# A change to a kernel

A Trainium2 kernel in raw Bass. Each change is traced through the code before it is run; then its result is given, and at the end why.

## The inputs

From the reference program:

~~~python
D_MODEL = 2048
BATCH = 1
SEQ = 256
DEPTH = 1
BLOCK = 128
N_BRANCH = 4
BRANCH_W = D_MODEL // 4
A_HEADS = 4
A_HD = BRANCH_W // (2 * A_HEADS)
B_WIDTH = BRANCH_W
B_BLOCKS = 8
B_CONV = 4
B_C = 8.0
C_HEADS = 4
C_HD = BRANCH_W // C_HEADS
D_HEADS = 8
D_KV = 2
D_GROUP = D_HEADS // D_KV
D_HD = BRANCH_W // D_HEADS
WINDOW = 128
D_FF = -(-8 * D_MODEL // (3 * 256)) * 256
IN_SIZES = (
    2 * A_HEADS * A_HD, 2 * A_HEADS * A_HD, 2 * A_HEADS * A_HD,
    B_WIDTH, B_WIDTH,
    C_HEADS * C_HD, C_HEADS * C_HD, C_HEADS * C_HD, C_HEADS,
    D_HEADS * D_HD, D_KV * D_HD, D_KV * D_HD,
    N_BRANCH * D_MODEL,
)
IN_COLS = sum(IN_SIZES)
RMS_EPS = 1e-6
NEG_INF = -1e30
HEAD_DIM = 128
N_MEM = 256
GRID_W = 64
DIL_PAIRS = ((128, 1), (512, 4), (2048, 16))
A_HEADS_PER_GROUP = 2
A_HEADS_2 = A_HEADS_PER_GROUP * len(DIL_PAIRS)
A_BLOCK = 64
B_Q_HEADS = 6
B_KV_HEADS = 2
B_QBLOCK = 128
ROPE_THETA = 10000.0
N_BRANCH_2 = 3
REL_BUCKETS = 32
REL_MAX_DIST = 1024
def setup_inputs(seed=0):
    out = dict(first_inputs(seed))
    for name, value in second_inputs(seed + 1).items():
        if name != "x":
            out[name + "_2"] = value
    return out
def setup_inputs(seed=0):
    import zlib
    import numpy as np
    out = dict(_drawn_inputs(seed))
    spreads = {}
    factors = {'b_gate': 8.0,
     'diff_lk1': 3.684,
     'diff_lq2': 3.863,
     'diff_subln': 5.655,
     'lru_ba': 8.0,
     'lru_bx': 8.0,
     'swa_sinks': 8.0,
     'norm_ffn': 3.802,
     'g_mix_2': 5.373,
     'g_qa_2': 8.0,
     'g_ka_2': 8.0,
     'g_qb_2': 8.0,
     'g_kb_2': 8.0,
     'g_mem_2': 8.0,
     'g_qc_2': 8.0,
     'g_kc_2': 8.0,
     'g_ffn_2': 8.0}
    for name, (base, spread) in spreads.items():
        noise = np.random.default_rng([zlib.crc32(name.encode()), seed]).standard_normal(out[name].shape)
        drawn = base * np.exp(spread * noise) if base else spread * noise
        out[name] = jnp.asarray(drawn.astype(out[name].dtype))
    for name, factor in factors.items():
        out[name] = (out[name] * factor).astype(out[name].dtype)
    return out
~~~

## The kernel

This version passes the check below. Parts that the changes do not touch are left out, as marked.

~~~python
import math
from contextlib import ExitStack
import numpy as np
import concourse.bass as bass
from concourse import mybir
F32 = mybir.dt.float32
F32R = mybir.dt.float32r
BF16 = mybir.dt.bfloat16
ALU = mybir.AluOpType
ACT = mybir.ActivationFunctionType
AX = mybir.AxisListType.X
P = 128
SEQ = 256
D = 2048
KT = D // P
BW = 512
NB = D // BW
D_FF = 5632
FF_PARTS = (6, 5)
CHUNK_KT = 4
HALF_KT = 2
RAW_SLOTS, PART_SLOTS = 3, 4
AHEAD = 3
# ... lines 24 to 26 left out
KB = 1024
SPANS = ((0, P), (P, 3 * P))
class Block:
    def __init__(self, label, name, b, k0, kn, cols, left, frees=1):
        self.label, self.name, self.b, self.k0, self.kn, self.cols = label, name, b, k0, kn, cols
        self.left, self.frees = left, frees
def stream_plan():
    full = lambda label, name, b, left, **kw: Block(label, name, b, 0, KT, BW, left, **kw)
    plan = [full(f"keep{b}", "w_in", b, "u") for b in range(5)]
# ... lines 36 to 42 left out
    def ffn(mark, gate, up, down, left):
        blocks, block = [], 0
# ... lines 45 to 54 left out
    for n, (y, tiles) in enumerate((("y_cross", 4), ("y_gqa", 6), ("y_dil", 2))):
# ... lines 56 to 63 left out
        self.blocks = stream_plan()
        self.at = {b.label: i for i, b in enumerate(self.blocks)}
        self.chunks, self.halves, self.last_half = [], [], []
# ... lines 67 to 81 left out
class Lanes:
    def __init__(self):
        self.movers, self.tasks, self.made, self.took = [], [], {}, []
    def step(self):
        for lane in (self.movers, self.tasks):
            while lane:
                piece = lane[0]
                if piece[2] > 0:
                    piece[2] -= 1
                    piece[3] += 1
                    break
                try:
                    piece[2] = (next(piece[1]) or 1) - 1
                    piece[3] += 1
                    break
                except StopIteration:
                    lane.remove(piece)
                    self.took.append((piece[0], piece[3]))
    def active(self, name):
        return any(piece[0] == name for lane in (self.movers, self.tasks) for piece in lane)
    def finish(self, name):
        while self.active(name):
            self.step()
    def mover(self, name, part):
        self.movers.append([name, part, 0, 0])
    def task(self, name, part):
        self.tasks.append([name, part, 0, 0])
# ... lines 109 to 113 left out
    def until(self, left, k):
        while self.made.get((left, k), 0) < parts_of(left):
            assert self.movers or self.tasks, (left, k)
            self.step()
# ... lines 118 to 150 left out
ROTATE = Steps("lo_a", "lo_b", "lo", "hi_a", "hi_b", "hi")
HEAD_RUNS = {"kc": [("kc", 0, 0, 4)], "qc": [("qc", 0, 0, 4)], "qb": [("qb", 0, 0, 4)],
             "kb": [("qb", 4, 0, 2), ("kb", 0, 2, 4)], "a0": [("qa", 0, 0, 4)],
# ... lines 154 to 159 stand in the diff
    return 2 if left == "y_dil" else 1
def turn_steps(j, left):
    return 2 if j == NB - 1 and left in ("m", "m2", "v", "v2") else 4
def walk(plan, lanes, stream, evacuate, part):
    def mover(name, *args):
        lanes.mover(name, part(name.split(":")[0], *args))
    def task(name, *args):
        lanes.task(name, part(name.split(":")[0], *args))
# ... lines 168 to 186 left out
    def residual(blocks, kind, left=None, gain=None):
# ... lines 188 to 194 left out
    def ffn(mark, left, gain):
        block = 0
        for half, n in enumerate(FF_PARTS):
            for j in range(n):
                gate, up = plan[f"{mark}gate{block + j}"], plan[f"{mark}up{block + j}"]
                stream(gate)
                if j:
                    lanes.finish(f"hidden_move:{mark}{half}{j - 1}")
                evacuate("ffn_gate", gate, mark, block + j)
                stream(up)
                evacuate("ffn_up", up, gate, mark, block + j)
                mover(f"hidden_move:{mark}{half}{j}", up, f"{mark}hidden{half}", j, block + j)
            last = half == len(FF_PARTS) - 1
# ... lines 208 to 217 stand in the diff
            stream(plan["keep_misc"])
# ... lines 219 to 226 stand in the diff
            task("lru")
        if b == 5:
            task("win")
    task("fox")
    mixing("", 4, ("lru", "diff", "win", "fox"))
    residual([f"out{j}" for j in range(NB)], "out", "v", 1)
    soon("ffn_rows:f1", "f1", at=1)
    task("memory")
# ... lines 235 to 260 left out
class Memory:
    def __init__(self, nc, ctx):
        self.nc = nc
        self.at = (nc.sbuf_base + 31) // 32 * 32
        x, raw = self.region(16 * KB), self.region(RAW_SLOTS * 8 * KB)
        hi, lo = self.region(PART_SLOTS * 4 * KB), self.region(PART_SLOTS * 4 * KB)
        u, r, q = self.region(32 * KB), self.region(48 * KB), self.region(48 * KB)
        spot = self.spot
        self.resid = spot("resid", x, 0, [2, D])
        self.raw = spot("raw", raw, 0, [RAW_SLOTS, CHUNK_KT * BW])
        self.w_hi = spot("w_hi", hi, 0, [PART_SLOTS, HALF_KT * BW], F32R)
        self.w_lo = spot("w_lo", lo, 0, [PART_SLOTS, HALF_KT * BW], F32R)
        self.ident, self.diag_mask = self.small("ident", [P]), self.small("diag_mask", [P])
        self.ones, self.junk = self.small("ones", [SEQ]), self.small("junk", [BW], BF16)
# ... lines 275 to 284 left out
        self.left = {}
        for name, base, kb, tiles in (("u", u, 0, KT), ("v", u, 0, KT), ("u2", u, 0, KT), ("v2", u, 0, KT),
                                      ("m", r, 0, KT), ("m2", r, 0, KT), ("f1hidden0", r, 0, 24),
                                      ("f1hidden1", r, 0, 24), ("f2hidden0", r, 0, 24), ("f2hidden1", r, 0, 24),
                                      ("mem", q, 8, KT), ("y_lru", q, 24, 4), ("y_diff", q, 32, 4),
                                      ("y_win", q, 40, 4), ("y_fox", r, 40, 4), ("y_cross", q, 36, 4),
                                      ("y_gqa", q, 24, 6), ("y_dil", q, 44, 2)):
# ... lines 292 to 301 left out
        self.keep = (self.lxT, self.lgT, self.aqT, self.akT, self.av, self.dqT, self.cqT, self.ckT, self.cv)
# ... lines 303 to 311 left out
        self.work, self.work2, self.xc = (spot("lru_work", q, 16, [4, SEQ]), spot("lru_work2", q, 20, [4, SEQ]),
                                          spot("xc", q, 24, [4, SEQ]))
        self.gate = [spot(f"gate{i}", q, 4 * i, [2, BW]) for i in range(2)]
        self.mixed = spot("mixed", q, 8, [2, D])
# ... lines 316 to 322 stand in the diff
        self.dest = {"qa": spot("qaT", r, 0, [6, SEQ]), "ka": spot("kaT", r, 6, [6, SEQ]),
                     "qb": spot("qbT", r, 18, [6, SEQ]), "kb": spot("kbT", r, 24, [2, SEQ]),
                     "qc": spot("qcT", r, 28, [4, SEQ]), "kc": spot("kcT", r, 32, [4, SEQ])}
# ... lines 326 to 353 left out
        self.bank = [ctx.enter_context(nc.psum_tensor(f"misc{i}", [P, BW], F32)) for i in range(4)]
# ... lines 355 to 357 left out
    def spot(self, name, base, kb, shape, dtype=F32):
        return self.nc.alloc_sbuf_tensor_at(name, [P, *shape], dtype, offset=base + int(kb * KB))
# ... lines 360 to 366 left out
    def stage_of(self, heads):
        return self.stage_m if heads == "kc" else self.stage[(HEADS.index(heads) + 1) % 2]
# ... lines 369 to 377 stand in the diff
    "x_squares", "q_scales", "keep_turned",
    "lru_dve", "lru_pe", "lru_act", "lam_landed", "diff_pe", "diff_dve", "diff_act", "diff_squares", "diff_root",
    "win_pe", "win_dve", "win_act", "fox_pe", "fox_dve", "fox_act", "sums_stored", "sums_landed",
    "bias_landed0", "bias_landed1", "gate_tanh", "mixed_added", "ffn_tanh", "ffn_scales", "v_squares", "u2_squares", "v2_squares",
    "mem_landed", "mem_squares", "gain12_done", "q_gain_done",
    "onehots_landed", "bias_rows_summed", "bias_rows_copied", "bias_rows_stored", "bias_spread",
# ... lines 384 to 390 stand in the diff
def columns_of(view, j):
    return view[:, j * BW:(j + 1) * BW]
def sync_program(e, m, s, plan, dram, out):
    def load_chunk(c):
        name, b, k, n, cols = plan.chunks[c]
        if c >= RAW_SLOTS:
            e.wait_ge(s["w_lo_done"], plan.last_half[c - RAW_SLOTS] + 1)
# ... lines 398 to 414 stand in the diff
        e.wait_ge(s["token0_done"], j + 1)
        e.dma_start(columns_of(out[0], j), columns_of(m.resid[:, 0, :], j)).then_inc(s["tokens_stored"], 16)
        e.wait_ge(s[f"acc_freed{b.slot}"], b.after)
        e.dma_start(columns_of(out[1], j), columns_of(m.resid[:, 1, :], j)).then_inc(s["tokens_stored"], 16)
    e.wait_ge(s["tokens_stored"], 16 * 2 * NB)
def pool_program(e, m, s, dram):
    scaled = [0]
    def inverse_root(o, squares, n, done):
        scaled[0] += 1
        e.tensor_scalar(o, squares, 1.0 / n, EPS, ALU.mult, ALU.add).then_inc(s["pool_scaled"], 1)
        e.wait_ge(s["pool_scaled"], scaled[0])
# ... lines 426 to 433 left out
    e.memset(m.ones[:, :], 1.0).then_inc(s["filled"], 1)
    e.memset(m.minus_half[:, :], -0.5).then_inc(s["filled"], 1)
    e.wait_ge(s["filled"], 2)
# ... lines 437 to 442 stand in the diff
                     ("table", m.table[0:32, :]),
                     ("lru_gate_w", m.gate_w[:, :, :])):
        e.dma_start(to, dram[name]).then_inc(s["consts_landed"], 16)
    e.dma_start(m.sink_rows[:, :], dram["sinks"].partition_broadcast(P)).then_inc(s["consts_landed"], 16)
    e.dma_start(m.lam_vec[:, :, :].rearrange("p a b -> p (a b)"), dram["lam_vectors"].partition_broadcast(P)).then_inc(
# ... lines 448 to 453 left out
    e.dma_start(dram["scratch_sums"], m.cfT[0:4, :]).then_inc(s["sums_stored"], 16)
    e.wait_ge(s["sums_stored"], 16)
    e.dma_start(m.sums_all[:, :, :].rearrange("p a b -> p (a b)"),
                dram["scratch_sums"].rearrange("a b -> (a b)").unsqueeze(0).partition_broadcast(P)).then_inc(
        s["sums_landed"], 16)
    row_root(1, m.row_scale["f1"][0])
    for j in range(NB):
        if j:
            e.wait_ge(s["mem_lo"], CHUNK_KT * j)
            e.wait_ge(s["mem_squares"], 2 * j)
        e.dma_start(m.memT[:, :, :], dram["memT"][:, CHUNK_KT * j:CHUNK_KT * (j + 1), :]).then_inc(s["mem_landed"], 16)
        for t in range(2):
            e.dma_start(m.mem_in[:, t, :], columns_of(dram["mem"][t], j)).then_inc(s["mem_landed"], 16)
    row_root(2, m.r_mem)
    def final_row(j):
        e.dma_start(m.final_row[j % 2][:, :],
                    dram["norm_final"][0:1, j * BW:(j + 1) * BW].partition_broadcast(P)).then_inc(
            s[f"final_row_landed{j % 2}"], 16)
    e.wait_ge(s["mem_lo"], KT)
    e.dma_start(m.onehots[0:33, :, :], dram["c_onehots"].rearrange("g p c -> p g c")).then_inc(s["onehots_landed"], 16)
    for g in range(3):
        e.wait_ge(s["bias_rows_copied"], g + 1)
        e.dma_start(dram["scratch_rows"][2 * g:2 * g + 2, :], m.bias_rows[0:2, :]).then_inc(s["bias_rows_stored"], 16)
        e.wait_ge(s["bias_rows_stored"], 16 * (g + 1))
        for h in (2 * g, 2 * g + 1):
            e.dma_start(dram["scratch_bias"][h], dram["scratch_rows"][h:h + 1, :].partition_broadcast(P)).then_inc(
# ... lines 480 to 484 left out
    e.dma_start(m.rope[:, :, :, :], dram["c_rope"]).then_inc(s["rope_landed"], 16)
    e.dma_start(m.head_gain_rows[:, :, :].rearrange("p a b -> p (a b)"),
                dram["head_gain_rows"].partition_broadcast(P)).then_inc(s["rope_landed"], 16)
# ... lines 488 to 496 left out
    for i in range(4):
        hh, qt = divmod(i, 2)
        if i >= 2:
            e.wait_ge(s["dil_pe"], DIL_PE("turn1", i - 2))
        for g in range(3):
            rows = dram["scratch_bias"][2 * g + hh]
# ... lines 503 to 505 left out
def tensor_program(e, m, s, plan):
    lanes = Lanes()
    ready, seen = {}, {}
    bank_free = [None] * 4
    turn = {"task": 0, "moved": 0}
    head_ready = {}
    def need(pair):
        sem, value = pair
        if seen.get(sem, 0) < value:
            seen[sem] = value
            e.wait_ge(s[sem], value)
    def freed(b):
        return (f"acc_freed{b.slot}", b.after)
    def task_bank():
        i = 2 + turn["task"] % 2
        turn["task"] += 1
        if bank_free[i]:
            need(bank_free[i])
        return i, m.bank[i]
    def matmul(o, w, x, start=True, stop=True):
        return e.matmul(o, w, x, start=start, stop=stop, skip_group_check=True)
    def transposes(o, tiles, done):
        need(("ident_landed", 16))
# ... lines 529 to 534 stand in the diff
        v = m.acc[b.slot]
# ... lines 536 to 547 stand in the diff
                for t in range(2):
                    o = v[:, t, 0:b.cols]
                    mm = matmul(o, tile(lhi, t), whi, first, last)
                    mm = matmul(o, tile(lhi, t), wlo, False, last)
                    mm = matmul(o, tile(llo, t), whi, False, last)
            mm.then_inc(s["half_read"], 1)
            lanes.step()
    def evacuate(kind, b, *more):
        pass
    def moved(left, j):
        yield turn_steps(j, left)
        turn["moved"] += 1
        tiles = range(4 * j, 4 * j + 4)
        lanes.wrote(left, tiles)
# ... lines 562 to 578 stand in the diff
        yield 1 + 4 + 3 + 16 + 1
        for n in range(4):
            i, bank = task_bank()
            need(("consts_landed", 16 * 10))
            need(("lru_dve", LRU_DVE("conv33")))
# ... lines 584 to 593 left out
    def paired_scores(o, q, k, done):
        for qt, (a, b) in enumerate(SPANS):
            for n in range(2):
                rows = slice(64 * n, 64 * n + 64)
                mm = matmul(o[n][:, a:b], q[rows, qt * P:(qt + 1) * P], k[rows, 0:b - a], qt == 0)
        mm.then_inc(s[done], 1)
    def banded_scores(o, q, k, done):
        for qt, (a, b) in enumerate(SPANS):
            mm = matmul(o[:, a:b], q[:, qt * P:(qt + 1) * P], k[:, 0:b - a], qt == 0)
        mm.then_inc(s[done], 1)
# ... lines 604 to 607 left out
    def diff():
# ... lines 609 to 636 left out
    def win():
        i, bank = task_bank()
# ... lines 639 to 642 left out
        for j in range(4):
# ... lines 644 to 658 left out
            for kv in range(2):
                rows = slice(64 * kv, 64 * kv + 64)
                mm = banded_av(bank[rows, :], m.dv, m.probT[kv], rows)
# ... lines 662 to 665 left out
    def fox():
        i, bank = task_bank()
# ... lines 668 to 693 left out
    def gate_tanh(b, q):
# ... lines 695 to 729 left out
        yield 12 if name in ("qb", "kb") else 7
        for kind, _, _, _ in HEAD_RUNS[name]:
            head_ready[kind] = ("heads_done", HEADS.index(name) + 1)
    def dense(name, n_heads, group, norms):
# ... lines 734 to 739 left out
        for h in range(n_heads):
# ... lines 741 to 745 left out
            for qt in range(2):
                mm = matmul(bank[:, qt * SEQ:(qt + 1) * SEQ], m.dest[kind][:, h, qt * P:(qt + 1) * P],
                            m.dest[keys][:, kv, :], qt == 0)
            mm.then_inc(s[f"{name}_pe"], 1)
# ... lines 750 to 766 left out
    def dil():
# ... lines 768 to 770 left out
        for n in range(4):
            hh, qt = divmod(n, 2)
            for g in range(3):
# ... lines 774 to 776 left out
                matmul(bank[:, 0:SEQ], m.dest["qa"][:, 2 * g + hh, qt * P:(qt + 1) * P],
                       m.dest["ka"][:, 2 * g + hh, :]).then_inc(s["dil_pe"], 1)
# ... lines 779 to 785 left out
                transposes(bank, [tile(flat, 3 * half + a) for a in range(3)], "dil_pe")
# ... lines 787 to 791 left out
            need(freed(plan["in2_4"]))
            for a in range(6):
                g, st = divmod(a, 2)
                mm = matmul(bank[:, 0:P], m.va[:, st, (2 * g + hh) * P:(2 * g + hh + 1) * P],
                            m.probdT[n % 2][:, g, st, :], a == 0, a == 5)
            mm.then_inc(s["dil_pe"], 1)
            yield
# ... lines 799 to 805 stand in the diff
    walk(plan, lanes, stream, evacuate, lambda name, *args: work[name](*args))
    return lanes.took
def scalar_program(e, m, s, plan, dram):
    lanes = Lanes()
    turn = {"moved": 0, "split": 0, "junk": None, "head_squares": 0}
    def activate(o, a, func, **kw):
        return e.activation(o, a, func, **kw)
    def scaled(o, a, scale):
        return e.activation(o, a, ACT.Copy, scale=scale)
    def square_sum(a, o, done, value):
        if turn["junk"]:
            e.wait_ge(s[turn["junk"][0]], turn["junk"][1])
# ... lines 818 to 829 stand in the diff
            e.activation(m.w_hi[:, n % PART_SLOTS, 0:HALF_KT * cols],
                         m.raw[:, c % RAW_SLOTS, o * cols:(o + HALF_KT) * cols], ACT.Copy).then_inc(s["w_hi_done"], 1)
            turn["split"] += 1
    def bias_in(b, q):
        assert not lanes.active("lru")
# ... lines 835 to 853 left out
    def evacuate(kind, b, *more):
        v = m.acc[b.slot]
        freed = s[f"acc_freed{b.slot}"]
        if kind == "keep":
            n = more[0]
            to, scale = m.keep[n], {2: m.r_q64, 5: m.r_q64, 6: m.r_q128}.get(n, m.r_mix)
            e.wait_ge(s["half_read"], b.done)
# ... lines 861 to 869 left out
            scaled(to[:, 1, :], v[:, 1, :], scale[:, 1:2]).then_inc(freed, 1)
        elif kind == "keep_misc":
            e.wait_ge(s["half_read"], b.done)
            e.wait_ge(s["filled"], 4)
# ... lines 874 to 879 left out
        elif kind == "scaled_gate":
            q = more[0]
            e.wait_ge(s["half_read"], b.done)
# ... lines 883 to 892 left out
        elif kind == "ffn_gate":
            mark, i = more
            half_r = m.row_scale[mark][1]
            e.wait_ge(s["half_read"], b.done)
            if i == 0:
                e.wait_ge(s["ffn_scales"], 2 if mark == "f1" else 4)
            e.wait_ge(s["moved_lo"], turn["moved"])
# ... lines 900 to 902 left out
        elif kind == "heads":
            name = more[0]
            row_scale = m.r_mem if name == "mem0" else m.r12
            e.wait_ge(s["half_read"], b.done)
# ... lines 907 to 914 left out
        elif kind == "values":
# ... lines 916 to 919 left out
            e.wait_ge(s["half_read"], b.done)
# ... lines 921 to 924 left out
    def moved(left, j, turned, gain=None):
        yield turn_steps(j, left)
        turn["moved"] += 1
        hi = m.left[left][0]
        e.wait_ge(s["moved_turned"], turn["moved"])
        if gain is None:
            i = activate(hi[:, 4 * j:4 * j + 4, :], turned[:, :, :], ACT.Copy)
        else:
            for k in range(4 * j, 4 * j + 4):
                i = scaled(hi[:, k, :], turned[:, k - 4 * j, :], m.gain(gain, k))
        i.then_inc(s["moved_hi"], 1)
        lanes.wrote(left, range(4 * j, 4 * j + 4))
        yield
# ... lines 938 to 967 stand in the diff
        yield 1 + 4 + 3 + 16 + 1
        for n in range(4):
# ... lines 970 to 980 left out
        activate(m.work[:, :, :], m.decay[:, :, :], ACT.Exp).then_inc(s["lru_act"], 1)
# ... lines 982 to 988 left out
        activate(m.work[:, :, :], m.work[:, :, :], ACT.Sqrt).then_inc(s["lru_act"], 1)
# ... lines 990 to 994 left out
        activate(m.left["y_lru"][0][:, :, :], m.work[:, :, :], ACT.Copy).then_inc(s["lru_act"], 1)
# ... lines 996 to 1005 left out
    def diff():
        for h in range(4):
# ... lines 1008 to 1021 left out
            scaled(m.y_tok[h % 2][:, :, :], bank[:, 0:SEQ].rearrange("p (a b) -> p a b", a=2), 1.0).then_inc(
# ... lines 1023 to 1026 left out
            scaled(m.left["y_diff"][0][:, h, :], bank[:, 0:SEQ], m.diff_cols[:, 0:1]).then_inc(s["diff_act"], 1)
            lanes.wrote("y_diff", [h])
            yield
    def win():
# ... lines 1031 to 1055 left out
    def fox():
# ... lines 1057 to 1077 left out
    def gate_tanh(b, q):
# ... lines 1079 to 1131 left out
    def heads(name, b):
# ... lines 1133 to 1138 left out
        if name == "kc":
            e.wait_ge(s["q_gain_done"], 1)
            e.wait_ge(s["consts_landed"], 16 * 10)
# ... lines 1142 to 1150 left out
    def dense(name, n_heads, group, norms):
# ... lines 1152 to 1154 left out
        for h in range(n_heads):
# ... lines 1156 to 1171 left out
            e.wait_ge(s[f"{name}_pe"], DENSE_PE("turn", h))
            scaled(pT[:, :, :], bank[:, :].rearrange("p (a b) -> p a b", a=2), 1.0).then_inc(s[f"{name}_act"], 1)
# ... lines 1174 to 1177 left out
            activate(m.left[f"y_{name}"][0][:, h, :], bank[:, 0:SEQ], ACT.Copy).then_inc(s[f"{name}_act"], 1)
            lanes.wrote(f"y_{name}", [h])
            yield
    def dil():
# ... lines 1182 to 1184 left out
        for n in range(4):
# ... lines 1186 to 1193 left out
            e.wait_ge(s["dil_dve"], DIL_DVE("max", n))
            activate(flat, flat, ACT.Exp, bias=stat[:, 0:1], accum_out=stat[:, 2:3]).then_inc(s["dil_act"], 1)
            yield 3
            for half in range(2):
                bank = task_bank()
                e.wait_ge(s["dil_pe"], DIL_PE(f"turn{half}", n))
                scaled(turned[:, 384 * half:384 * (half + 1)], bank[:, 0:384], 1.0).then_inc(s["dil_act"], 1)
            yield
            bank = task_bank()
            yield
            e.wait_ge(s["dil_pe"], DIL_PE("av", n))
# ... lines 1205 to 1217 stand in the diff
    walk(plan, lanes, stream, evacuate, lambda name, *args: work[name](*args))
    return lanes.took
def vector_program(e, m, s, plan):
    lanes = Lanes()
    turn = {"split": 0, "moved": 0, "bank": 0, "total": 0}
    def tt(o, a, b, op):
        return e.tensor_tensor(o, a, b, op)
    def ts(o, a, s1, op0, s2=None, op1=None):
        return e.tensor_scalar(o, a, s1, None, op0) if op1 is None else e.tensor_scalar(o, a, s1, s2, op0, op1)
# ... lines 1227 to 1235 stand in the diff
                s["w_lo_done"], 1)
            turn["split"] += 1
    def stream(b):
        for j in range(b.n):
            split_ahead(b.first + j)
            for i in range(HALF_KT):
                lanes.until(b.left, HALF_KT * j + i)
            lanes.step()
    def evacuate(kind, b, *more):
        v = m.acc[b.slot]
        freed = s[f"acc_freed{b.slot}"]
        if kind == "biased_gate":
# ... lines 1248 to 1250 left out
            e.wait_ge(s["half_read"], b.done)
            stt(gate[:, 1, :], v[:, 1, :], m.r_mix[:, 1:2], gate[:, 0, :], ALU.mult, ALU.add)
            stt(gate[:, 0, :], v[:, 0, :], m.r_mix[:, 0:1], gate[:, 0, :], ALU.mult, ALU.add).then_inc(freed, 1)
        elif kind == "branch":
# ... lines 1255 to 1260 left out
            else:
                e.wait_ge(s["gate_tanh"], q + 1)
            e.wait_ge(s["half_read"], b.done)
# ... lines 1264 to 1269 left out
            if n:
                e.wait_ge(freed, b.after)
                if n > 1:
                    e.wait_ge(s["mixed_added"], (12 if mark else 0) + NB * (n - 2) + c + 1)
# ... lines 1274 to 1282 stand in the diff
                    i = tt(x, v[:, t, :], x, ALU.add)
                if kind == "out_tokens" and t == 0:
                    i.then_inc(s["token0_done"], 1)
            i.then_inc(freed, 1)
        elif kind == "ffn_gate":
# ... lines 1288 to 1292 left out
        elif kind == "ffn_up":
# ... lines 1294 to 1298 left out
            e.wait_ge(s["half_read"], b.done)
            stt(sig[:, 0, :], sig[:, 0, :], half_r2[:, 0:1], v[:, 0, :], ALU.mult, ALU.mult)
            stt(sig[:, 1, :], sig[:, 1, :], half_r2[:, 1:2], v[:, 1, :], ALU.mult, ALU.mult).then_inc(freed, 1)
    def turn_squares(tokens, turned, steps, done):
        squares = tokens.rearrange("p t (m n b) -> p t m n b", m=4, n=4)
        to = turned[:, :, :].rearrange("p m (t i b) -> p t m i b", t=2, i=4)
        for n in range(16):
            i, f = divmod(n, 4)
            mm = e.transpose(to[32 * f:32 * f + 32, :, :, i, :], squares[32 * i:32 * i + 32, :, :, f, :])
            if n == 15:
                mm.then_inc(s[done], 1)
            if (n + 1) % (16 // steps) == 0:
                yield
    def moved(left, j, tokens, turned, gain=None):
        yield from turn_squares(tokens, turned, turn_steps(j, left), "moved_turned")
        turn["moved"] += 1
        hi, lo = m.left[left]
        e.wait_ge(s["moved_hi"], turn["moved"])
        if gain is None:
            tiles = slice(4 * j, 4 * j + 4)
# ... lines 1319 to 1329 left out
    def row_total(squares, done, value):
        e.wait_ge(s[done], value)
        tt_total = e.tensor_reduce(m.totals[turn["total"]], squares.rearrange("p (t j) -> p t j", j=NB), AX, ALU.add)
        tt_total.then_inc(s["row_total"], 1)
        turn["total"] += 1
    def take_low(left, source, gain, k, hi_done, lo_done):
        hi, lo = m.left[left]
        e.wait_ge(s[hi_done], k + 1)
# ... lines 1338 to 1354 stand in the diff
        e.wait_ge(s["lam_landed"], 16)
        for i in range(2):
            tt(m.lam_vec[:, 2 * i, :], m.lam_vec[:, 2 * i, :], m.lam_vec[:, 2 * i + 1, :], ALU.mult).then_inc(done, 1)
            e.wait_ge(done, at(f"prod{i}"))
            e.tensor_reduce(lam[:, i:i + 1], m.lam_vec[:, 2 * i, :], AX, ALU.add).then_inc(done, 1)
        yield
        e.wait_ge(s["diff_act"], DIFF_ACT("lam"))
        tt(lam[:, 2:3], lam[:, 1:2], lam[:, 0:1], ALU.subtract).then_inc(done, 1)
        e.wait_ge(done, at("lam_diff"))
        ts(m.lam_col, lam[:, 2:3], -LAM_INIT, ALU.add).then_inc(done, 1)
        e.wait_ge(s["consts_landed"], 16 * 10)
# ... lines 1366 to 1371 stand in the diff
        steps = [n]
        def after(i):
# ... lines 1374 to 1396 left out
    def lru():
        done, at = s["lru_dve"], LRU_DVE
        e.wait_ge(s["consts_landed"], 16 * 10)
# ... lines 1400 to 1403 left out
        tt(m.soft_e, m.lru_cols[:, 7, :], m.neg, ALU.min).then_inc(done, 1)
# ... lines 1405 to 1409 left out
        tt(m.soft, m.soft, m.neg, ALU.add).then_inc(done, 1)
# ... lines 1411 to 1435 left out
        stt(m.work[:, :, :], m.work[:, :, :], 1.0, m.work2[:, :, :], ALU.add, ALU.mult).then_inc(done, 1)
        yield 3
        e.wait_ge(s["lru_act"], LRU_ACT("tanh"))
        ts(m.decay[:, :, :], m.work[:, :, :], 1.0, ALU.add).then_inc(done, 1)
        yield 2
        e.wait_ge(done, at("decay"))
        tt(m.work[:, :, :], m.decay[:, :, :], m.decay[:, :, :], ALU.mult).then_inc(done, 1)
        yield 2
        e.wait_ge(done, at("decay2"))
        stt(m.work[:, :, :], m.work[:, :, :], 1.0, m.work2[:, :, :], ALU.add, ALU.mult).then_inc(done, 1)
        yield 2
        e.wait_ge(done, at("loss"))
        ts(m.work[:, :, :], m.work[:, :, :], -1.0, ALU.mult, 2.0 ** -100, ALU.max).then_inc(done, 1)
# ... lines 1449 to 1478 left out
        hi, lo = m.left["y_lru"]
# ... lines 1480 to 1486 left out
    def diff():
        done, at = s["diff_dve"], DIFF_DVE
        gain = m.diff_cols
        for h in range(4):
# ... lines 1491 to 1529 left out
            hi, lo = m.left["y_diff"]
# ... lines 1531 to 1535 left out
    def win():
        done, at = s["win_dve"], WIN_DVE
        ts(m.neg_sink, m.sink_rows[:, :], -1.0, ALU.mult).then_inc(done, 1)
        bank = task_bank()
# ... lines 1540 to 1542 left out
        for j in range(4):
# ... lines 1544 to 1571 left out
            hi, lo = m.left["y_win"]
# ... lines 1573 to 1576 left out
    def fox():
        done, at = s["fox_dve"], FOX_DVE
        rows = slice(0, 36)
        f, exp_f, v, v2 = (m.fox_work[rows, i, :] for i in range(4))
        log, neg = m.fox_log[rows, 0, :], m.fox_log[rows, 1, :]
        bank = task_bank()
# ... lines 1583 to 1608 left out
        for h in range(4):
# ... lines 1610 to 1627 left out
            hi, lo = m.left["y_fox"]
# ... lines 1629 to 1632 left out
    def gate_tanh(b, q):
# ... lines 1634 to 1647 left out
        left, first = ("v", 0) if mark == "f1" else ("v2", 2)
# ... lines 1649 to 1693 left out
    def heads(name, b):
# ... lines 1695 to 1706 left out
        def rotate(t):
# ... lines 1708 to 1712 left out
            x0, x1, work = pairs[:, :, :, 0], pairs[:, :, :, 1], m.rope_work[:, :, :]
# ... lines 1714 to 1721 left out
            tt(work, x1, cos, ALU.mult).then_inc(done, 1)
            e.wait_ge(done, at("hi_b", k))
            tt(outs[:, :, :, 1], outs[:, :, :, 1], work, ALU.add).then_inc(done, 1)
# ... lines 1725 to 1728 left out
        if rotary:
# ... lines 1730 to 1735 left out
            e.wait_ge(s["rotate"], ROTATE("hi", n - 3))
# ... lines 1737 to 1743 left out
    def dense(name, n_heads, group, norms):
# ... lines 1745 to 1747 left out
        done = s[f"{name}_dve"]
        for h in range(n_heads):
# ... lines 1750 to 1762 left out
            hi, lo = m.left[f"y_{name}"]
            e.wait_ge(s[f"{name}_act"], DENSE_ACT("y_hi", h))
            tt(lo[:, h, :], bank[:, 0:SEQ], hi[:, h, :].bitcast(F32), ALU.subtract).then_inc(done, 1)
            lanes.wrote(f"y_{name}", [h])
            yield
    def dil():
# ... lines 1769 to 1771 left out
        done, at = s["dil_dve"], DIL_DVE
        for n in range(4):
# ... lines 1774 to 1777 left out
            for g in range(3):
                bank = task_bank()
                e.wait_ge(s["dil_pe"], DIL_PE(f"scores{g}", n))
                tt(p[:, g, :], bank[:, 0:SEQ], p[:, g, :], ALU.add).then_inc(done, 1)
# ... lines 1782 to 1785 left out
            e.wait_ge(s["dil_act"], DIL_ACT("exp", n))
# ... lines 1787 to 1795 left out
            hi, lo = m.left["y_dil"]
            o = slice(qt * P, (qt + 1) * P)
            e.wait_ge(s["dil_act"], DIL_ACT("y_hi", n))
# ... lines 1799 to 1805 stand in the diff
    walk(plan, lanes, stream, evacuate, lambda name, *args: work[name](*args))
    return lanes.took
def build(nc, dram, out):
    plan = Stream()
# ... lines 1810 to 1830 left out
def blocks(w, width=BW):
# ... lines 1832 to 1834 left out
def column(v):
    return np.ascontiguousarray(v.reshape(-1, P).T)
def constants():
    pos = np.arange(P, dtype=np.float32)
    diff = pos[:, None] - pos[None, :]
# ... lines 1840 to 1868 left out
def lay_out(i):
# ... lines 1870 to 1879 left out
    for k, n in enumerate(order):
        wb = i["w_branch"][0, n]
        a[f"w_branch{k}"] = blocks(wb[pair] if n == 3 else wb)
    a["w_out"] = blocks(i["w_out"][0])
    a["w_ffn_gate"], a["w_ffn_up"] = blocks(i["w_ffn_gate"][0]), blocks(i["w_ffn_up"][0])
    a["w_ffn_down"] = blocks(i["w_ffn_down"][0])
    a["x"] = i["x"].reshape(2, P, D)
# ... lines 1887 to 1892 stand in the diff
    a["lru_cols"] = np.stack([column(i["lru_conv_w"][0, j]) for j in range(4)] +
                             [column(i[n][0]) for n in ("lru_conv_b", "lru_ba", "lru_bx", "lru_lambda")], 1)
    diag = np.zeros((2, 4, P, P), np.float32)
    for g, n in enumerate(("lru_wa", "lru_wx")):
# ... lines 1897 to 1922 left out
def kernel(**inputs):
# ... lines 1924 to 1927 left out
    dram = {n: nc.dram_tensor(f"in_{n}", v.shape, mybir.dt.from_np(v.dtype), kind="ExternalInput").ap()
            for n, v in arrays.items()}
    dram["scratch_bias"] = nc.dram_tensor("scratch_bias", (6, P, BW), F32, kind="Internal").ap()
    dram["scratch_rows"] = nc.dram_tensor("scratch_rows", (6, BW), F32, kind="Internal").ap()
    dram["scratch_sums"] = nc.dram_tensor("scratch_sums", (4, SEQ), F32, kind="Internal").ap()
# ... lines 1933 to 1936 left out
~~~

## The check

Each version is built for the chip and then run in the instruction-level simulator with its race detector on. The run must end, and the outputs must be finite and agree with the reference within bounds. A version can fail by a data race, a semaphore race, a deadlock, NaN or inf, wrong values, a read of memory that it has not written, or a refusal by the build. The simulator fills memory that was never written with NaN and refuses most reads of bytes that still belong to an earlier tile. The race detector takes semaphore waits and drains, with what follows from them, as order. Queue order serves between TensorE's matmuls and transposes, except in the row-tile case below; on another engine it does not order a compute instruction's write after an earlier compute instruction's read, whatever the distance. It also counts as data races, when nothing orders them, two engines on one PSUM bank and 32-partition quadrant, reads included; two matmuls from different row tiles of one tiling mode into one bank and quadrant; and two Pool instructions in which different Q7 cores both read or both write the same 16 partitions, the cores being counted from each operand's start partition. A wait on an engine's compute instruction covers its earlier compute instructions. Most reads of SBUF or PSUM bytes last written under another tensor's name are refused, padding included.

## Change 1, to the kernel above

~~~diff
--- before.py
+++ after.py
@@ -154,6 +154,8 @@
              "a1": [("qa", 4, 0, 2), ("ka", 0, 2, 4)], "a2": [("ka", 2, 0, 4)]}
 HEADS = tuple(HEAD_RUNS)
 KEEP_TURNED = (0, 1, 2, 3, 5, 6, 7)
+WARM_UP = 4
+X_TILES = ((0,), (1,), *((k, k + 1) for k in range(2, KT, 2)))
 BLOCK_HEADS = {"mem0": "kc", "in2_0": "qc", "in2_1": "qb", "in2_2": "kb", "in2_5": "a0", "in2_6": "a1",
                "in2_7": "a2"}
 def parts_of(left):
@@ -208,10 +210,9 @@
             downs = [f"{mark}down{half}{j}" for j in range(NB)]
             residual(downs, "out_tokens" if last and mark == "f2" else "down", left if last else None, gain)
             block += n
-    for j in range(NB):
-        mover(f"x_move:{j}", j)
+    for n, tiles in enumerate(X_TILES):
+        mover(f"x_move:{n}", tiles)
     task("rows")
-    task("lam")
     lanes.step()
     for b in range(9):
         if b == 5:
@@ -219,8 +220,12 @@
             evacuate("keep_misc", plan["keep_misc"])
             task("diff")
         stream(plan[f"keep{b}"])
-        lanes.finish("rows")
-        evacuate("keep", plan[f"keep{b}"], b)
+        if b == 0:
+            task("first_out", plan["keep0"])
+            task("lam")
+        else:
+            lanes.finish("first_out")
+            evacuate("keep", plan[f"keep{b}"], b)
         if b in KEEP_TURNED:
             mover(f"keep_turn:{b}", plan[f"keep{b}"], b)
         if b == 0:
@@ -316,7 +321,8 @@
         self.silu = [spot(f"silu{i}", q, 4 * i, [2, BW]) for i in range(2)]
         self.spare = [spot(f"spare{i}", q, 4 * i, [4, SEQ]) for i in range(2)]
         self.mixed_turned = spot("mixed_turned", q, 24, [4, SEQ])
-        self.xT, self.memT = spot("xT", r, 0, [KT, SEQ]), spot("memT", q, 40, [CHUNK_KT, SEQ])
+        self.x_first = spot("x_first", r, 0, [KT + 2 * SEQ])
+        self.xT, self.memT = spot("xT", r, 4 * KT / KB, [KT, SEQ]), spot("memT", q, 40, [CHUNK_KT, SEQ])
         self.mem_in = spot("mem_in", q, 44, [2, BW])
         self.onehots, self.bias_rows = spot("onehots", q, 40, [3, BW]), spot("bias_rows", q, 46, [BW])
         self.final_row = [spot(f"final_row{i}", q, 40 + 2 * i, [BW]) for i in range(2)]
@@ -369,9 +375,12 @@
     def turned_of(self, heads):
         return self.heads_turned[0 if heads == "kc" else 1]
     def gain(self, which, k):
+        if which == "mix":
+            return self.x_first[:, k:k + 1]
         return self.gain12[:, k:k + 1] if which == "12" else self.gains[:, which, k:k + 1]
 SEMAPHORES = (
-    "ident_landed", "gains_landed", "first_landed", *(f"xT_landed{j}" for j in range(NB)), "consts_landed", "filled", "act_warm",
+    "ident_landed", "gains_landed", "first_landed0", "first_landed1", "first_hi", "first_lo", "x_first_landed",
+    *(f"xT_landed{j}" for j in range(NB)), "consts_landed", "filled", "act_warm",
     *(f"x_landed{t}{j}" for t in range(2) for j in range(NB)), *(f"raw_landed{i}" for i in range(RAW_SLOTS)),
     "w_hi_done", "w_lo_done", "half_read", "acc_freed0", "acc_freed1",
     "u_hi", "u_lo", "mem_hi", "mem_lo", "heads_squared", "heads_done", "moved_turned", "moved_hi", "moved_lo", "row_total", "row_root", "pool_scaled",
@@ -384,7 +393,7 @@
     "final_row_landed0", "final_row_landed1", "normed", "norm_squares", "rope_landed",
     "head_squares", "head_root", "head_scaled", "rotate",
     "cross_pe", "cross_dve", "cross_act", "gqa_pe", "gqa_dve", "gqa_act",
-    "skew_landed0", "skew_landed1", "dil_pe", "dil_dve", "dil_act", "token0_done", "tokens_stored",
+    "skew_landed0", "skew_landed1", "dil_pe", "dil_dve", "dil_act", "token0_done", "token0_read", "tokens_stored",
 )
 def tile(view, j):
     return view[:, j * P:(j + 1) * P]
@@ -398,17 +407,17 @@
         e.dma_start(m.raw[:, c % RAW_SLOTS, 0:n * cols], dram[name][b, :, k * cols:(k + n) * cols]).then_inc(
             s[f"raw_landed{c % RAW_SLOTS}"], 16)
     half = HALF_KT * BW
-    e.dma_start(m.raw[:, 0, 0:half], dram["w_in"][0, :, 0:half]).then_inc(s["first_landed"], 16)
+    for i in range(HALF_KT):
+        e.dma_start(columns_of(m.raw[:, 0, :], i), columns_of(dram["w_in"][0], i)).then_inc(s[f"first_landed{i}"], 16)
     e.dma_start(m.raw[:, 0, half:2 * half], dram["w_in"][0, :, half:2 * half]).then_inc(s["raw_landed0"], 16)
     for j in range(1, NB):
         tiles = slice(CHUNK_KT * j, CHUNK_KT * (j + 1))
         e.dma_start(m.xT[:, tiles, :], dram["xT"][:, tiles, :]).then_inc(s[f"xT_landed{j}"], 16)
-        if j < RAW_SLOTS:
-            load_chunk(j)
+        load_chunk(j)
     for j in range(NB):
         for t in range(2):
             e.dma_start(columns_of(m.resid[:, t, :], j), columns_of(dram["x"][t], j)).then_inc(s[f"x_landed{t}{j}"], 16)
-    for c in range(RAW_SLOTS, len(plan.chunks)):
+    for c in range(NB, len(plan.chunks)):
         load_chunk(c)
     for j in range(NB):
         b = plan[f"f2down1{j}"]
@@ -437,6 +446,8 @@
     e.memset(m.table[32:33, :], 1.0).then_inc(s["filled"], 1)
     e.wait_ge(s["filled"], 3)
     e.memset(m.cf_tok[:, :, :], 0.0).then_inc(s["filled"], 1)
+    e.wait_ge(s[f"x_landed1{NB - 1}"], 16)
+    e.dma_start(m.ident[:, :], dram["c_ident"]).then_inc(s["ident_landed"], 16)
     for name, to in (("c_diag_mask", m.diag_mask[:, :]), ("c_dist_a", m.dist_a[:, :]), ("c_dist_d", m.dist_d[:, :]),
                      ("lru_cols", m.lru_cols[:, :, :]), ("subln_col", m.subln_col[:, :]),
                      ("head_gain_cols", m.head_gain_cols[:, :]), ("fox_bias", m.fox_bias[0:36, :]),
@@ -529,6 +540,19 @@
         for i, a in enumerate(tiles):
             t = e.transpose(o[:, i * P:(i + 1) * P], a, m.ident[:, :])
         t.then_inc(s[done], 1)
+    def last_half(b, v, hi, lo):
+        left_hi, left_lo = m.left[b.left]
+        for t in range(2):
+            for i in range(HALF_KT):
+                kt = b.kn - HALF_KT + i
+                need(ready[b.left, kt])
+                whi, wlo = hi[:, i * b.cols:(i + 1) * b.cols], lo[:, i * b.cols:(i + 1) * b.cols]
+                o, last = v[:, t, 0:b.cols], i == HALF_KT - 1
+                matmul(o, tile(left_hi[:, kt, :], t), whi, False, last)
+                matmul(o, tile(left_hi[:, kt, :], t), wlo, False, last)
+                mm = matmul(o, tile(left_lo[:, kt, :], t), whi, False, last)
+            mm.then_inc(s["half_read" if t else "token0_read"], 1)
+        lanes.step()
     def stream(b):
         if b.before:
             need((f"acc_freed{b.slot}", b.before))
@@ -536,12 +560,18 @@
         left_hi, left_lo = m.left[b.left]
         for j in range(b.n):
             h = b.first + j
-            e.wait_ge(s["w_lo_done"], h + 1)
+            if h:
+                e.wait_ge(s["w_lo_done"], h + 1)
             hi, lo = m.w_hi[:, h % PART_SLOTS, :], m.w_lo[:, h % PART_SLOTS, :]
+            if h == len(plan.halves) - 1:
+                last_half(b, v, hi, lo)
+                continue
             for i in range(HALF_KT):
                 kt = HALF_KT * j + i
                 first, last = kt == 0, kt == b.kn - 1
                 lanes.until(b.left, kt)
+                if h == 0:
+                    need(("w_lo_done" if i else "first_lo", 1))
                 need(ready[b.left, kt])
                 whi, wlo = hi[:, i * b.cols:(i + 1) * b.cols], lo[:, i * b.cols:(i + 1) * b.cols]
                 lhi, llo = left_hi[:, kt, :], left_lo[:, kt, :]
@@ -562,17 +592,19 @@
         for k in tiles:
             ready[left, k] = ("moved_lo", turn["moved"])
         yield
-    def x_move(j):
-        for k in range(CHUNK_KT * j, CHUNK_KT * (j + 1)):
+    def x_move(tiles):
+        for k in tiles:
             ready["u", k] = ("u_lo", k + 1)
             lanes.wrote("u", [k])
         yield
     def rows():
-        yield 7
+        yield 10
+    def first_out(b):
+        yield
     def lam():
         yield 2
     def keep_turn(block, b):
-        yield 8
+        yield 8 if b else 9
     def turned(b):
         return ("keep_turned", KEEP_TURNED.index(b) + 1)
     def lru():
@@ -799,7 +831,10 @@
             bank_free[i] = ready["y_dil", hh] = ("dil_dve", DIL_DVE("y_lo", n))
             lanes.wrote("y_dil", [hh])
             yield
-    work = {"x_move": x_move, "rows": rows, "lam": lam, "keep_turn": keep_turn, "lru": lru, "diff": diff, "win": win, "fox": fox, "gate_tanh": gate_tanh,
+    e.wait_ge(s["filled"], 1)
+    for _ in range(WARM_UP):
+        matmul(m.bank[0][:, 0:SEQ], m.ones[:, 0:P], m.ones[:, :])
+    work = {"x_move": x_move, "rows": rows, "first_out": first_out, "lam": lam, "keep_turn": keep_turn, "lru": lru, "diff": diff, "win": win, "fox": fox, "gate_tanh": gate_tanh,
             "mixed_move": mixed_move, "row_squares": row_squares, "resid_move": resid_move, "ffn_rows": ffn_rows,
             "hidden_move": hidden_move, "memory": memory, "final_rows": final_rows, "table": table, "norm": norm,
             "heads": heads, "dense": dense, "dil": dil}
@@ -818,12 +853,18 @@
         e.activation(m.junk[:, 0:a.shape[1]], a, ACT.Square, accum_out=o).then_inc(s[done], 1)
         turn["junk"] = (done, value)
     def split_ahead(h):
-        while turn["split"] < min(h + min(AHEAD, h + 1) + 1, len(plan.halves)):
+        while turn["split"] < min(h + min(AHEAD, h // 2) + 1, len(plan.halves)):
             n = turn["split"]
             c, o, cols = plan.halves[n]
             if n == 0:
-                e.wait_ge(s["first_landed"], 16)
-            elif o == 0 or n == 1:
+                for i in range(HALF_KT):
+                    lanes.until("u", i)
+                    e.wait_ge(s[f"first_landed{i}"], 16)
+                    e.activation(columns_of(m.w_hi[:, 0, :], i), columns_of(m.raw[:, 0, :], i), ACT.Copy).then_inc(
+                        s["w_hi_done" if i else "first_hi"], 1)
+                turn["split"] = 1
+                continue
+            if o == 0 or n == 1:
                 e.wait_ge(s[f"raw_landed{c % RAW_SLOTS}"], 16 * (c // RAW_SLOTS + 1))
             if n >= PART_SLOTS:
                 e.wait_ge(s["half_read"], n - PART_SLOTS + 1)
@@ -938,30 +979,37 @@
     def task_bank():
         turn["bank"] = turn.get("bank", -1) + 1
         return m.bank[2 + turn["bank"] % 2]
-    def x_move(j):
-        if j == 0:
+    def x_move(tiles):
+        if tiles[0] == 0:
+            e.wait_ge(s["x_first_landed"], 16)
+        elif tiles[0] == 2:
+            e.wait_ge(s["xT_landed0"], 16)
             e.wait_ge(s["gains_landed"], 16)
-        e.wait_ge(s[f"xT_landed{j}"], 16)
-        for k in range(CHUNK_KT * j, CHUNK_KT * (j + 1)):
-            scaled(m.left["u"][0][:, k, :], m.xT[:, k, :], m.gain(0, k)).then_inc(s["u_hi"], 1)
+        elif tiles[0] % CHUNK_KT == 0:
+            e.wait_ge(s[f"xT_landed{tiles[0] // CHUNK_KT}"], 16)
+        for k in tiles:
+            scaled(m.left["u"][0][:, k, :], m.xT[:, k, :], m.gain("mix", k)).then_inc(s["u_hi"], 1)
             lanes.wrote("u", [k])
         yield
     def rows():
-        yield
+        yield 5
         for j in range(NB):
-            yield
             for t in range(2):
                 e.wait_ge(s[f"x_landed{t}{j}"], 16)
                 square_sum(columns_of(m.resid[:, t, :], j), m.squares_x[:, NB * t + j:NB * t + j + 1],
                            "x_squares", 2 * j + t + 1)
-        yield 2
+            yield
+        yield
+    def first_out(b):
+        evacuate("keep", b, 0)
+        yield
     def lam():
         yield
         e.wait_ge(s["diff_dve"], DIFF_DVE("sum1"))
         activate(m.attn[3][:, 0:2], m.attn[3][:, 0:2], ACT.Exp).then_inc(s["diff_act"], 1)
         yield
     def keep_turn(block, b):
-        yield 8
+        yield 8 if b else 9
     def lru():
         e.wait_ge(s["lru_dve"], LRU_DVE("e"))
         activate(m.soft_e, m.soft_e, ACT.Exp).then_inc(s["lru_act"], 1)
@@ -1205,13 +1253,13 @@
             activate(m.left["y_dil"][0][:, hh, qt * P:(qt + 1) * P], bank[:, 0:P], ACT.Copy).then_inc(s["dil_act"], 1)
             lanes.wrote("y_dil", [hh])
             yield
+    e.dma_start(m.x_first[:, :], dram["x_first"]).then_inc(s["x_first_landed"], 16)
+    e.dma_start(m.xT[:, 2:CHUNK_KT, :], dram["xT"][:, 2:CHUNK_KT, :]).then_inc(s["xT_landed0"], 16)
     e.dma_start(m.gains[:, :, :], dram["gains"]).then_inc(s["gains_landed"], 16)
-    e.dma_start(m.xT[:, 0:CHUNK_KT, :], dram["xT"][:, 0:CHUNK_KT, :]).then_inc(s["xT_landed0"], 16)
-    e.dma_start(m.ident[:, :], dram["c_ident"]).then_inc(s["ident_landed"], 16)
     e.wait_ge(s["filled"], 2)
     scaled(m.junk[:, 0:16], m.minus_half[:, :], 1.0).then_inc(s["act_warm"], 1)
     turn["junk"] = ("act_warm", 1)
-    work = {"x_move": x_move, "rows": rows, "lam": lam, "keep_turn": keep_turn, "lru": lru, "diff": diff, "win": win, "fox": fox, "gate_tanh": gate_tanh,
+    work = {"x_move": x_move, "rows": rows, "first_out": first_out, "lam": lam, "keep_turn": keep_turn, "lru": lru, "diff": diff, "win": win, "fox": fox, "gate_tanh": gate_tanh,
             "mixed_move": mixed_move, "row_squares": row_squares, "resid_move": resid_move, "ffn_rows": ffn_rows,
             "hidden_move": hidden_move, "memory": memory, "final_rows": final_rows, "table": table, "norm": norm,
             "heads": heads, "dense": dense, "dil": dil}
@@ -1227,9 +1275,18 @@
     def stt(o, a, c, b, op0, op1):
         return e.scalar_tensor_tensor(o, a, c, b, op0, op1)
     def split_ahead(h):
-        while turn["split"] < min(h + min(AHEAD, h + 1) + 1, len(plan.halves)):
+        while turn["split"] < min(h + min(AHEAD, h // 2) + 1, len(plan.halves)):
             n = turn["split"]
             c, o, cols = plan.halves[n]
+            if n == 0:
+                for i in range(HALF_KT):
+                    lanes.until("u", i)
+                    e.wait_ge(s["w_hi_done" if i else "first_hi"], 1)
+                    tt(columns_of(m.w_lo[:, 0, :], i), columns_of(m.raw[:, 0, :], i),
+                       columns_of(m.w_hi[:, 0, :], i).bitcast(F32), ALU.subtract).then_inc(
+                        s["w_lo_done" if i else "first_lo"], 1)
+                turn["split"] = 1
+                continue
             hi, lo = m.w_hi[:, n % PART_SLOTS, 0:HALF_KT * cols], m.w_lo[:, n % PART_SLOTS, 0:HALF_KT * cols]
             e.wait_ge(s["w_hi_done"], n + 1)
             tt(lo, m.raw[:, c % RAW_SLOTS, o * cols:(o + HALF_KT) * cols], hi.bitcast(F32), ALU.subtract).then_inc(
@@ -1274,9 +1331,14 @@
                 tt(m.mixed[:, :, cs], m.mixed[:, :, cs], gate[:, :, :], ALU.add).then_inc(s["mixed_added"], 1)
         elif kind in ("out", "down", "out_tokens"):
             j = more[0]
-            e.wait_ge(s["half_read"], b.done)
+            if b is plan.blocks[-1]:
+                e.wait_ge(s["token0_read"], 1)
+            else:
+                e.wait_ge(s["half_read"], b.done)
             for t in range(2):
                 x = columns_of(m.resid[:, t, :], j)
+                if t and b is plan.blocks[-1]:
+                    e.wait_ge(s["half_read"], b.done)
                 if kind == "out":
                     i = stt(x, v[:, t, :], 0.5, x, ALU.mult, ALU.add)
                 else:
@@ -1338,17 +1400,19 @@
         stt(lo[:, k, :], source, m.gain(gain, k), hi[:, k, :].bitcast(F32), ALU.mult, ALU.subtract).then_inc(
             s[lo_done], 1)
         lanes.wrote(left, [k])
-    def x_move(j):
-        for k in range(CHUNK_KT * j, CHUNK_KT * (j + 1)):
-            take_low("u", m.xT[:, k, :], 0, k, "u_hi", "u_lo")
+    def x_move(tiles):
+        for k in tiles:
+            take_low("u", m.xT[:, k, :], "mix", k, "u_hi", "u_lo")
         yield
     def rows():
-        yield 6
+        yield 9
         row_total(m.squares_x, "x_squares", 8)
         yield
         e.wait_ge(s["row_root"], 1)
         ts(m.r_q64, m.r_mix, 64 ** -0.5, ALU.mult)
         ts(m.r_q128, m.r_mix, 128 ** -0.5, ALU.mult).then_inc(s["q_scales"], 1)
+    def first_out(b):
+        yield
     def lam():
         done, at = s["diff_dve"], DIFF_DVE
         lam, gain = m.attn[3], m.diff_cols
@@ -1366,6 +1430,8 @@
         ts(gain[:, 0:1], m.subln_col[:, :], 1.0 - LAM_INIT, ALU.mult).then_inc(done, 1)
         yield
     def keep_turn(block, b):
+        if b == 0:
+            yield
         e.wait_ge(s[f"acc_freed{block.slot}"], block.after)
         yield from turn_squares(m.keep_tok[KEEP_TURNED.index(b) % 2][:, :, :], m.keep[b], 8, "keep_turned")
     def log1p(o, a, v, v2, done, n):
@@ -1799,7 +1865,7 @@
             tt(lo[:, hh, o], bank[:, 0:P], hi[:, hh, o].bitcast(F32), ALU.subtract).then_inc(done, 1)
             lanes.wrote("y_dil", [hh])
             yield
-    work = {"x_move": x_move, "rows": rows, "lam": lam, "keep_turn": keep_turn, "lru": lru, "diff": diff, "win": win, "fox": fox, "gate_tanh": gate_tanh,
+    work = {"x_move": x_move, "rows": rows, "first_out": first_out, "lam": lam, "keep_turn": keep_turn, "lru": lru, "diff": diff, "win": win, "fox": fox, "gate_tanh": gate_tanh,
             "mixed_move": mixed_move, "row_squares": row_squares, "resid_move": resid_move, "ffn_rows": ffn_rows,
             "hidden_move": hidden_move, "memory": memory, "final_rows": final_rows, "table": table, "norm": norm,
             "heads": heads, "dense": dense, "dil": dil}
@@ -1887,6 +1953,7 @@
     a["mem"] = i["mem_2"].reshape(2, P, D)
     for to, of in (("xT", i["x"]), ("memT", i["mem_2"])):
         a[to] = of.reshape(SEQ, KT, P).transpose(2, 1, 0)
+    a["x_first"] = np.concatenate([column(i["norm_mix"].reshape(-1)), a["xT"][:, 0:2, :].reshape(P, 2 * SEQ)], 1)
     a["gains"] = np.stack([column(i[n].reshape(-1)) for n in
                            ("norm_mix", "norm_ffn", "norm_final", "g_mix_2", "g_ffn_2", "g_mem_2")], 1)
     a["norm_final"] = i["norm_final"].reshape(1, D)
~~~

### Trace

1. The hunks, in order.
- Constants: `WARM_UP = 4`; `X_TILES` = (0), (1), (2,3) … (14,15).
- `walk`: nine `x_move` movers; `lam` moves behind a new task `first_out`.
- `Memory`: new `x_first` at `r`+0, 528 floats; `xT` moves to `r`+64 bytes; `gain("mix", k)` reads `x_first`.
- Semaphores added: `first_landed0/1`, `first_hi`, `first_lo`, `x_first_landed`, `token0_read`.
- `sync_program`: first weight half in two DMAs; `load_chunk(3)` moves ahead of the `resid` loads.
- `pool_program`: the `ident` DMA moves here, after `x_landed13`.
- `tensor_program`: `last_half`, waits for h = 0, new yields, four warm-up matmuls into `bank[0]`.
- `scalar_program`: shorter look-ahead, split of half 0 by columns, new `x_move`, `rows`, `first_out`; DMAs now `x_first`, `xT[:, 2:4]`, `gains`.
- `vector_program`: the same split, `token0_read` in `evacuate`, `x_move` with gain "mix".
- `lay_out`: `x_first` = 16 gain columns followed by `xT` tiles 0 and 1.

2. Byte layout of the two names. `x_first` covers `r`+0 to `r`+2112 (528 × 4). `xT` has offset `int(4 * 16 / 1024 * 1024)` = 64, and each tile is 1024 bytes. Tile 0 is 64–1088, tile 1 is 1088–2112, tile 2 starts at 2112. Tiles 0 and 1 of `xT` therefore lie wholly inside `x_first`. `xT` ends at 16448, inside the 48 KiB region; what else lies at `r`+16 KiB is in omitted lines.

3. Who writes `xT` under that name? The old DMA `m.xT[:, 0:CHUNK_KT, :]` is removed. The scalar queue now writes `m.xT[:, 2:CHUNK_KT, :]`, tiles 2 and 3. The sync queue writes tiles 4–7, 8–11 and 12–15 for j = 1, 2, 3. No instruction writes tiles 0 and 1 as `xT`. Their only writer is `e.dma_start(m.x_first[:, :], dram["x_first"])`.

4. Who reads them, and under which name? `lanes.step()` in `walk` runs the first mover with `tiles = (0,)`. ScalarE waits `x_first_landed` ≥ 16, then issues `scaled(m.left["u"][0][:, k, :], m.xT[:, k, :], m.gain("mix", k))` with k = 0. The scale `x_first[:, 0:1]` is read under its writer's name. The stream input `m.xT[:, 0, :]` is bytes 64–1088, last written as `x_first`. The order is sound and the values are the intended ones. The check, however, refuses this read of bytes last written under another tensor's name. Does an alias close this? The two are separate `spot` calls, each its own `alloc_sbuf_tensor_at`, and the hunk shows both lines in full. `x_move` names `m.xT` on both engines. The read is refused, on every schedule. VectorE's `take_low("u", m.xT[:, k, :], "mix", …)` repeats it for k = 0, and both repeat it for k = 1.

5. What can run before that read? On ScalarE: three DMAs, `filled` ≥ 2, and the warm activation into `junk`. On TensorE: `e.wait_ge(s["filled"], 1)`, then matmuls of `ones[:, 0:P]` by `ones[:, :]`. The first two Pool memsets, `ones` and `minus_half`, both increment `filled`, with no wait between them. Can value 1 be met by the second memset? The Trainium skill, "GPSIMD Engine Reference", states that an instruction completes when all eight cores are done and that each core takes instructions in turn, though cores are not held in step. Both memsets span 128 partitions, so the second cannot be done on all cores before the first. The check also lets a wait on an engine's compute instruction cover its earlier compute ones. Value 1 covers `ones`.

6. Legality of the warm-up. Both operands are F32 in SBUF, K = 128, M = 128, N = 256. The output is 256 fp32 columns, half a bank, with `start=True, stop=True`. The four writes share a bank on one engine in one row tile, where queue order serves. A later non-PE user of `bank[0]` needs a wait on some later TensorE instruction.

7. Split of half 0, run by hand. For h = 0 the bound is min(0 + 0 + 1) = 1, so n = 0 only. For i = 0, ScalarE waits `first_landed0` and writes `w_hi[:, 0, 0:512]`, raising `first_hi`. For i = 1 it steps mover (1,), waits `first_landed1`, and raises `w_hi_done` to 1. VectorE mirrors this with `first_lo` and `w_lo_done` = 1. Counts stay at n + 1 for later halves. TensorE needs `first_lo` ≥ 1 for kt 0 and `w_lo_done` ≥ 1 for kt 1. Mover (1,) has no DMA wait and relies on `x_first_landed`, already waited on the same queue. For n = 1, `raw_landed0` ≥ 16 is met by the second-half DMA. Bounds go h = 1 → 2, h = 2 → 4, h = 6 → 10; each exceeds h, so the needed half is always split.

8. Does the earlier `load_chunk(3)` deadlock? It waits `w_lo_done` ≥ `last_half[0]` + 1 = 2. Half 1 is split at h = 1, needing `raw_landed0`, `xT_landed0`, `gains_landed` and u tiles 0 to 3, all issued before. The `resid` loads follow. `rows` on ScalarE idles five steps before waiting on `x_landed`, by which time half 1 is split. No cycle shows. Slot 0's second fill brings `raw_landed0` to 32, which matches `16 * (3 // 3 + 1)`.

9. Step counts across engines. `rows`: TensorE 10; ScalarE 5 + 4 + 1 = 10; VectorE 9 + 1 = 10, with its scale ops issued on the closing call. `keep_turn` for b = 0: 9, 9, and 1 + 8. `first_out`: one step each. Tasks run in order, so `first_out` follows `rows`. The `keep_turn:0` mover on VectorE yields once before waiting on `acc_freed`, which leaves that same step for the `rows` tail. How far `rows` has advanced at that point depends on VectorE's `stream` steps.

10. The `ident` move. Pool waits `x_landed13` ≥ 16 before `ident` and the constants. Those loads depend only on step 8. `transposes` still has `need(("ident_landed", 16))`. The gains wait moves to tiles (2,3) on ScalarE, and "mix" no longer uses `gains`.

11. `last_half`. Token 0's six matmuls raise `token0_read`; token 1's raise `half_read`, once as before. VectorE reads `v[:, 0, :]` while TensorE writes `v[:, 1, :]`. With 512 fp32 columns each t fills 2 KiB, so these are separate banks if `acc` is bank-aligned; its allocation is omitted. Each t's final matmul carries `last`. The t = 1 read waits `half_read` ≥ `b.done`.

12. Weighing. The fault of step 4 is certain and falls on ScalarE's first `x_move` activation, the earliest real compute. The warm-up closes on the printed lines, and the open points in steps 9 and 11 come later and are only possible. The forecast is a refused read of `xT` tile 0, whose bytes were last written as `x_first`.

Verdict before the run: it reads memory that it has not written, or goes out of bounds (chance of passing: 12 in 100).

### Result

The version read memory that it had not written, or went out of bounds.

~~~text
RuntimeError: Attempt to read data for sbuf tensor xT_148 (id: 105) accessed memory that's potentially conflicting with
  - x_first_147 (line 365, 
~~~

## Trying a fix

Step 4 found this fault. The message's reader, `xT_148`, is `m.xT[:, 0, :]`; the conflicting `x_first_147` is the name under which those bytes were written, and 365 is its line. The message is cut after that. A repair must read tiles 0 and 1, on both engines, as `x_first`.

~~~diff
--- before.py
+++ after.py
@@ -323,5 +323,5 @@
         self.mixed_turned = spot("mixed_turned", q, 24, [4, SEQ])
         self.x_first = spot("x_first", r, 0, [KT + 2 * SEQ])
-        self.xT, self.memT = spot("xT", r, 4 * KT / KB, [KT, SEQ]), spot("memT", q, 40, [CHUNK_KT, SEQ])
+        self.xT, self.memT = spot("xT", r, 4 * (KT + 2 * SEQ) / KB, [KT - 2, SEQ]), spot("memT", q, 40, [CHUNK_KT, SEQ])
         self.mem_in = spot("mem_in", q, 44, [2, BW])
         self.onehots, self.bias_rows = spot("onehots", q, 40, [3, BW]), spot("bias_rows", q, 46, [BW])
@@ -375,4 +375,8 @@
     def turned_of(self, heads):
         return self.heads_turned[0 if heads == "kc" else 1]
+    def x_tile(self, k):
+        if k < 2:
+            return self.x_first[:, KT + k * SEQ:KT + (k + 1) * SEQ]
+        return self.xT[:, k - 2, :]
     def gain(self, which, k):
         if which == "mix":
@@ -413,5 +417,5 @@
     for j in range(1, NB):
         tiles = slice(CHUNK_KT * j, CHUNK_KT * (j + 1))
-        e.dma_start(m.xT[:, tiles, :], dram["xT"][:, tiles, :]).then_inc(s[f"xT_landed{j}"], 16)
+        e.dma_start(m.xT[:, tiles.start - 2:tiles.stop - 2, :], dram["xT"][:, tiles, :]).then_inc(s[f"xT_landed{j}"], 16)
         load_chunk(j)
     for j in range(NB):
@@ -989,5 +993,5 @@
             e.wait_ge(s[f"xT_landed{tiles[0] // CHUNK_KT}"], 16)
         for k in tiles:
-            scaled(m.left["u"][0][:, k, :], m.xT[:, k, :], m.gain("mix", k)).then_inc(s["u_hi"], 1)
+            scaled(m.left["u"][0][:, k, :], m.x_tile(k), m.gain("mix", k)).then_inc(s["u_hi"], 1)
             lanes.wrote("u", [k])
         yield
@@ -1255,5 +1259,5 @@
             yield
     e.dma_start(m.x_first[:, :], dram["x_first"]).then_inc(s["x_first_landed"], 16)
-    e.dma_start(m.xT[:, 2:CHUNK_KT, :], dram["xT"][:, 2:CHUNK_KT, :]).then_inc(s["xT_landed0"], 16)
+    e.dma_start(m.xT[:, 0:CHUNK_KT - 2, :], dram["xT"][:, 2:CHUNK_KT, :]).then_inc(s["xT_landed0"], 16)
     e.dma_start(m.gains[:, :, :], dram["gains"]).then_inc(s["gains_landed"], 16)
     e.wait_ge(s["filled"], 2)
@@ -1403,5 +1407,5 @@
     def x_move(tiles):
         for k in tiles:
-            take_low("u", m.xT[:, k, :], "mix", k, "u_hi", "u_lo")
+            take_low("u", m.x_tile(k), "mix", k, "u_hi", "u_lo")
         yield
     def rows():
~~~

The two tensors no longer overlap: `x_first` ends at `r`+2112, where the 14-tile `xT` starts, and `xT` still ends at `r`+16448. Tiles 2 to 15 keep their bytes, and every tile is read under the name that its DMA wrote. The waits are unchanged. The risks are a left-out use of `xT` and a second fault, in the warm-up bank, the task steps or `last_half`. A hand count of the steps shows no cycle, so a pass is more likely than not. Chance of passing: 77 in 100.

The patched version passed the check.

The pass confirms that the refusal came from the two names over tiles 0 and 1. Each tile keeps its address, data and waits, so the program does the same as before and only the check is quiet; it was not run on a chip. "A repair must read tiles 0 and 1" as `x_first` is too strong: one allocation serving both names would do. Nothing is given up. The smaller `xT` was not tested apart from `x_tile`.

## Why change 1 failed

The deciding rule is the check's: most reads of SBUF or PSUM bytes under a name other than the one that last wrote them are refused. Before the change a DMA into `m.xT[:, 0:CHUNK_KT, :]` wrote those tiles under their own name. By the code, only the checker objects: the read follows the wait on `x_first_landed` at 16, and those bytes hold tiles 0 and 1 (not run on a chip).

The trace in hindsight. The forecast was right, and by the real cause. Step 4 decided it, on the byte layout of step 2 and the list of writers in step 3. The open points were what else lies at `r`+16 KiB in step 2, the progress of `rows` in step 9 and the alignment of `acc` in step 11. The patched version keeps the end of `xT` and the code of the other two points, so those points, the `filled` wait of step 5 and the deadlock question of step 8 are settled for the check only.

To carry over. When a change merges loads into one DMA by placing a second tensor over the first one's bytes, list for each range read the name it was last written under. Most reads through one allocation of bytes last written through another at an overlapping offset fail this check even with correct waits and data, whereas reading each tile through the allocation that its DMA wrote passed here.
